# A change to a kernel

A Trainium2 kernel in raw Bass. Each change is traced through the code before it is run; then its result is given, and at the end why.

## The inputs

From the reference program:

~~~python
D_MODEL = 1024
BATCH = 1
SEQ = 256
DEPTH = 2
N_A_LAYERS = DEPTH // 2
N_B_LAYERS = DEPTH - N_A_LAYERS
A_HEADS = 8
A_DK = 128
A_DV = 128
A_KEY_W = A_HEADS * A_DK
A_VAL_W = A_HEADS * A_DV
A_CONV_CH = 2 * A_KEY_W + A_VAL_W
A_IN_W = A_CONV_CH + A_VAL_W + 2 * A_HEADS
CONV_W = 4
CHUNK = 64
B_HEADS = 8
B_DH = 128
B_W = B_HEADS * B_DH
MOBA_BLOCK = 256
MOBA_TOPK = 3
Q_SUB = 32
N_BUCKETS = 32
MAX_DIST = 2048
EPS = 1e-6
N_MIXERS = 2
RET_HEADS = 4
RET_QK_DIM = D_MODEL // RET_HEADS
RET_V_DIM = 2 * D_MODEL // RET_HEADS
RET_QK_WIDTH = RET_HEADS * RET_QK_DIM
RET_WIDTH = RET_HEADS * RET_V_DIM
ROPE_BASE = 10000.0
ATT_HEADS = 16
ATT_HEAD_DIM = 2 * D_MODEL // ATT_HEADS
ATT_WIDTH = ATT_HEADS * ATT_HEAD_DIM
LEFT_CHUNKS = 8
BAND = (LEFT_CHUNKS + 1) * CHUNK
MAX_REL = 2 * CHUNK
N_RET_LAYERS = (DEPTH + 1) // 2
N_ATT_LAYERS = DEPTH // 2
_drawn_inputs = setup_inputs
def setup_inputs(seed=0):
    out = dict(first_inputs(seed))
    for name, value in second_inputs(seed + 1).items():
        if name != "x":
            out[name + "_2"] = value
    return out
def setup_inputs(seed=0):
    import zlib
    import numpy as np
    out = dict(_drawn_inputs(seed))
    spreads = {}
    factors = {'a_norm_g': 4.999,
     'a_out_norm_g': 8.0,
     'kv_norm_g': 8.0,
     'b_norm_g': 8.0,
     'rel_bias': 2.736,
     'final_norm_g': 4.723,
     'att_q_g_2': 7.877,
     'att_k_g_2': 7.725}
    for name, (base, spread) in spreads.items():
        noise = np.random.default_rng([zlib.crc32(name.encode()), seed]).standard_normal(out[name].shape)
        drawn = base * np.exp(spread * noise) if base else spread * noise
        out[name] = jnp.asarray(drawn.astype(out[name].dtype))
    for name, factor in factors.items():
        out[name] = (out[name] * factor).astype(out[name].dtype)
    return out
~~~

## The kernel

This version passes the check below. Parts that the changes do not touch are left out, as marked.

~~~python
import numpy as np
import concourse.bass as bass
from concourse import mybir
from contextlib import ExitStack
P = 128
S = 256
D = 1024
KT = D // P
HEADS = 8
DH = 128
EPS = 1e-6
F32 = mybir.dt.float32
F32R = mybir.dt.float32r
I32 = mybir.dt.int32
U8 = mybir.dt.uint8
ALU = mybir.AluOpType
ACT = mybir.ActivationFunctionType
AX = mybir.AxisListType
NEG = -1e30
COLS = {}
_at = 0
for _name, _n in (("a_norm", 8), ("kv_norm", 8), ("b_norm", 8), ("final_norm", 8), ("norm2", 16), ("ret_gn", 16),
# ... lines 23 to 26 left out
N_COLS = _at
C_IDENT, C_CAUSAL, C_STRICT, C_ONEHOT, N_CONST = 0, 128, 256, 384, 640
LEVELS = 7
N_CHUNKS = 112
RAW = 3
UNITS = 4
ADA_UNITS = 48
JOB_OUT_A, JOB_B, JOB_OUT_B, JOB_C, JOB_OUT_C, JOB_D, JOB_OUT_D, N_JOBS = 16, 20, 36, 40, 64, 68, 100, 104
def chunks_of(job):
    if job < JOB_OUT_C:
        return [job]
    if job < JOB_D:
        return [JOB_OUT_C + 2 * (job - JOB_OUT_C) + h for h in range(2)]
    if job < JOB_OUT_D:
        return [job + 4]
    return [JOB_OUT_D + 4 + 2 * (job - JOB_OUT_D) + h for h in range(2)]
def two_blocks(nc, x_in, wts, ada_w, cols_in, const_in, lmask_in, w_ab, rel_b, rel_d, dtab, pos, out,
               scr_b, scr_d):
    ctx = ExitStack()
    with ctx:
        def sb(name, shape, dt=F32):
            return ctx.enter_context(nc.sbuf_tensor(name, shape, dt))
        def sem(name):
            return ctx.enter_context(nc.semaphore(name))
# ... lines 51 to 59 left out
        cols = sb("columns", [P, N_COLS])
        cst = sb("cst", [P, N_CONST])
        ones = sb("ones", [P, P])
        epsc = sb("epsc", [P, 2])
        mod = sb("mod", [P, 48])
# ... lines 65 to 67 left out
        ident = cst[:, C_IDENT:C_IDENT + P]
# ... lines 69 to 71 left out
        def col(name, k=0):
            return cols[:, COLS[name] + k:COLS[name] + k + 1]
        def A(at, *shape, parts=P):
            n = int(np.prod(shape))
            v = ar[0:parts, at:at + n]
            if len(shape) == 2:
                v = v.rearrange("p (a b) -> p a b", a=shape[0])
            if len(shape) == 3:
                v = v.rearrange("p (a b c) -> p a b c", a=shape[0], b=shape[1])
            return v
# ... lines 82 to 100 left out
        ada_sum = sb("ada_sum", [P, 6, P])
# ... lines 102 to 104 left out
        bias_at = 0
# ... lines 106 to 111 left out
        ts = A(16384, 2, 384)
        pt = A(17152, 2, 384)
# ... lines 114 to 125 left out
        rcol = sb("rcol", [16, 1])
        ps = [ctx.enter_context(nc.psum_tensor(f"ps{i}", [P, 512], F32)) for i in range(8)]
        pj = [ps[0], ps[1]]
        ssb = ps[2]
        def v2(b, w=S):
            return b[:, :].rearrange("p (a b) -> p a b", b=w)
        def group_banks(g):
            return (ps[0], ps[1], ps[7], ps[2]) if g % 2 else (ps[3], ps[4], ps[5], ps[6])
        x_in_sem = sem("x_in")
        cols_in_sem = sem("cols_in")
        const_in_sem = sem("const_in")
        ab_in_sem = sem("ab_in")
        rel_in_sem = sem("rel_in")
# ... lines 139 to 148 left out
        ss_read_sem = sem("ss_read")
# ... lines 150 to 192 left out
        ada_used_sem = sem("ada_used")
        ada_mul_sem = sem("ada_mul")
        ada_step_sem = sem("ada_step")
        mod_ok_sem = sem("mod_ok")
# ... lines 197 to 207 left out
        pT_ok_sem = sem("pT_ok")
        pT_v_sem = sem("pT_v")
# ... lines 210 to 252 left out
        def _(pool):
# ... lines 254 to 266 left out
            def ada_unit(u):
                b = ring[:, u % 2, :, :]
                pool.wait_ge(ada_in[u % 2], 16 * (u // 2 + 1))
                pool.tensor_tensor(b, b, sil[:, :].unsqueeze(2).to_broadcast([P, KT, P]), ALU.mult).then_inc(ada_step_sem, 1)
                pool.wait_ge(ada_step_sem, 3 * u + 1)
                pool.tensor_tensor(b[:, 0:4, :], b[:, 0:4, :], b[:, 4:8, :], ALU.add).then_inc(ada_step_sem, 1)
                pool.wait_ge(ada_step_sem, 3 * u + 2)
                pool.tensor_tensor(b[:, 0:2, :], b[:, 0:2, :], b[:, 2:4, :], ALU.add).then_inc(ada_step_sem, 1)
                pool.wait_ge(ada_step_sem, 3 * u + 3)
                if u >= 6:
                    pool.wait_ge(ada_used_sem, u - 5)
                pool.tensor_tensor(ada_sum[:, u % 6, :], b[:, 0, :], b[:, 1, :], ALU.add).then_inc(ada_mul_sem, 1)
            pool.wait_ge(bias_sb_sem, 1)
            pool.dma_start(scr_b.rearrange("p h t -> h p t"), fb[0:8, :].unsqueeze(1).to_broadcast([8, P, 512])).then_inc(scr_out_sem, 16)
# ... lines 281 to 290 left out
            pool.wait_ge(rel_d_in_sem, 16)
            pool.tensor_scalar(fb[:, 0:127], fb[:, 127:254], 0.0, fb[:, 127:128], ALU.mult, ALU.add).then_inc(boot_sem, 1)
            pool.tensor_scalar(fb[:, 384:512], fb[:, 255:383], 0.0, fb[:, 383:384], ALU.mult, ALU.add).then_inc(boot_sem, 1)
            pool.wait_ge(boot_sem, 2)
            pool.dma_start(scr_d.rearrange("p h t -> h p t"), fb[:, :].unsqueeze(1).to_broadcast([16, P, 512])).then_inc(scr_out_sem, 16)
# ... lines 296 to 309 left out
        def _(pe):
            own_ss = [0]
            def mm(o, l, r, start, stop, skip=True):
                return pe.matmul(o, l, r, start=start, stop=stop, skip_group_check=skip)
            def job(J, form, hi, lo, ready=None):
                bank = v2(pj[J % 2])
                pe.wait_ge(bank_free[J % 2], J // 2)
                cs = chunks_of(J)
                for n, c in enumerate(cs):
                    for half in range(2):
                        unit = 2 * c + half
                        pe.wait_ge(lo_ok_sem, unit + 1)
                        for kk in range(4):
                            k = 4 * half + kk
                            kx = 8 * n + k
                            if ready is not None and k % 2 == 0 and n == 0:
                                pe.wait_ge(h_ok_sem, ready + k // 2 + 1)
                            for t in range(2):
                                w = slice(t * P, t * P + P)
                                for a, (ws, hs) in enumerate(((whi, hi), (whi, lo), (wlo, hi))):
                                    first = n == 0 and k == 0 and t == 0 and a == 0
                                    last = n == len(cs) - 1 and k == KT - 1 and a == 2
                                    if form == "T":
                                        m = mm(bank[:, t, :], ws[:, unit % UNITS, kk, w], hs[:, kx, :], first, last)
                                    else:
                                        m = mm(bank[:, t, :], hs[:, kx, w], ws[:, unit % UNITS, kk, :], first, last)
                        m.then_inc(w_units_sem, 1)
            def sums(src, n, width, cnt_sem, cnt):
                pe.wait_ge(ss_read_sem, own_ss[0])
                for t in range(n):
                    if cnt_sem is not None:
                        pe.wait_ge(cnt_sem, cnt(t))
                    m = mm(ssb[:, 0:width], ones[:, :], src(t), t == 0, t == n - 1)
                m.then_inc(ss_ok_sem, 1)
                own_ss[0] += 1
            def ada(n):
                pe.wait_ge(mod_ok_sem, n)
                for u in range(6 * n, 6 * n + 6):
                    pe.wait_ge(ada_mul_sem, u + 1)
                    mm(ps[7][:, u % 6:u % 6 + 1], ada_sum[:, u % 6, :], ones[:, 0:1], True, True).then_inc(ada_used_sem, 1)
            pe.wait_ge(ones_ok_sem, 6)
            sums(lambda t: xsq_a[:, t, :], 8, S, sq_ok_sem, lambda t: t // 2 + 1)
            pe.wait_ge(const_in_sem, 16)
            def turn_values(i):
                pe.wait_ge(vsil_ok_sem, i + 1)
                pe.wait_ge(vb_ok_sem, i)
                for n in range(4):
                    m = pe.transpose(ps[3][:, n * P:n * P + P], vsil[:, n // 2, (n % 2) * P:(n % 2) * P + P], ident)
                m.then_inc(vT_ok_sem, 1)
            def key_sums(i):
                sums(lambda t: sq_a[:, 2:4, :], 1, 512, qk_sq_sem, lambda t: 2 * i + 2)
            for i in range(4):
# ... lines 362 to 373 left out
                if i == 0:
# ... lines 375 to 378 left out
                    pe.wait_ge(rel_in_sem, 16)
                    mm(ps[4][0:8, 0:S], A(8192, 8, parts=32), onehot, True, True).then_inc(bias_ps_sem, 1)
                job(3 * i + 2, "T", hhi, hlo)
                sums(lambda t: sq_a[:, 0:2, :], 1, 512, qk_sq_sem, lambda t: 2 * i + 1)
# ... lines 383 to 402 left out
            def keys_turned(c, b0, b1):
                for h in range(8):
                    m = pe.transpose((b0 if h < 4 else b1)[:, (h % 4) * P:(h % 4) * P + P], kh[:, h, c * P:c * P + P], ident)
                m.then_inc(kT_ok_sem, 1)
            pe.wait_ge(ss_read_sem, own_ss[0])
            keys_turned(1, ps[2], ps[7])
            pe.wait_ge(vb_ok_sem, 4)
            groups = [(0, 0), (0, 4), (1, 0), (1, 4)]
            for g, (c, h0) in enumerate(groups):
# ... lines 412 to 415 left out
                if g > 1:
                    pe.wait_ge(nt_ok_sem, max(g - 1, 0))
                sc = slice(c * P, c * P + P)
                gb = group_banks(g)
# ... lines 420 to 433 left out
            for lv in range(LEVELS):
                n = 1 << lv
                for g in range(4):
# ... lines 437 to 439 left out
                    for m4 in range(4):
                        blk = 4 * g + m4
                        T = tt[:, blk, :].rearrange("p (a two b) -> p a two b", two=2, b=n)[:, :, 0, :]
# ... lines 443 to 445 left out
                for g in range(4):
                    b = ps[2 + g]
                    if lv:
                        pe.wait_ge(u_ok_sem, max(4 * (lv - 1) + g + 1, 0))
                    pe.wait_ge(pe_v_sem, 4 * lv + g + 1)
                    for m4 in range(4):
# ... lines 452 to 454 left out
                for g in range(4):
                    b = ps[6 + g % 2]
                    k = 4 * lv + g
                    pe.wait_ge(t_ok_sem, k + 1)
                    pe.wait_ge(u_ok_sem, max(k - 1, 0))
                    for m4 in range(4):
                        m = pe.transpose(b[:, m4 * P:m4 * P + P], tt[:, 4 * g + m4, :], ident)
# ... lines 462 to 489 left out
            for i in range(4):
                b = ps[4 + i % 2]
                pe.wait_ge(vn1v_sem, i // 2 + 1)
                pe.wait_ge(o_split_sem, max(i - 1, 0))
                for n in range(2):
                    h = 2 * i + n
# ... lines 496 to 502 left out
                job(J, "T", ohi, olo)
            def x_sums(n):
                sums(lambda t: xsq[:, t, :], 8, S, sq_ok_sem, lambda t: 4 * n + t // 2 + 1)
            def attend(J0, pairs, soft0, o0, h_q, h_kv, normed, ready, extra):
                def turn(i):
                    pe.wait_ge(p_soft_sem, soft0 + i + 1)
                    for hh in range(2):
                        pe.wait_ge(pT_v_sem, 2 * (soft0 + i) + hh)
                        for a, c0 in enumerate((256, 0, 128)):
                            m = pe.transpose(ps[5][:, a * P:a * P + P], ts[:, hh, c0:c0 + P], ident)
                        m.then_inc(pT_ok_sem, 1)
                def mix(i):
                    pe.wait_ge(pT_v_sem, 2 * (soft0 + i) + 2)
                    Jv = J0 + 4 * i + 3
                    pe.wait_ge(bank_free[Jv % 2], Jv // 2 + 1)
                    pe.wait_ge(o_split_sem, o0 + i)
                    for hh in range(2):
                        mm(ps[6][:, hh * S:hh * S + S], vs[:, 0, hh * P:hh * P + P], pt[:, hh, 0:256], hh == 0, False)
                        m = mm(ps[6][:, hh * S + P:hh * S + S], vs[:, 1, hh * P:hh * P + P], pt[:, hh, 256:384], False, hh == 1)
                    m.then_inc(o_ok_sem, 1)
                for i in range(pairs):
                    J = J0 + 4 * i
                    job(J, "T", *h_q, ready=ready[0] if i == 0 else None)
                    job(J + 1, "T", *h_kv, ready=ready[1] if i == 0 else None)
                    if i:
                        turn(i - 1)
                    extra(i, 0)
                    if normed:
                        sums(lambda t: sqb[:, 0:2, :], 1, 512, qk_sq_sem, lambda t: 8 + 2 * i + 1)
                    job(J + 2, "T", *h_q)
                    if i:
                        mix(i - 1)
                    extra(i, 1)
                    if normed:
                        sums(lambda t: sqb[:, 2:4, :], 1, 512, qk_sq_sem, lambda t: 8 + 2 * i + 2)
                    job(J + 3, "S", *h_kv)
                    if normed:
                        pe.wait_ge(qk_ok_sem, 8 + 2 * i + 2)
                    else:
                        for b in range(2):
                            pe.wait_ge(bank_free[b], J // 2 + 1)
                    pe.wait_ge(t_soft_sem, 2 * (soft0 + i))
                    for hh in range(2):
                        mm(ps[3 + hh][:, 0:256], qn[:, hh, P:S], kn[:, hh, :], True, False)
                        m = mm(ps[3 + hh][:, 256:384], qn[:, hh, 0:P], kn[:, hh, 0:P], False, True)
                        m.then_inc(s_ok_sem, 1)
                turn(pairs - 1)
                mix(pairs - 1)
            x_sums(1)
            def ada_b(i, part):
                if part and i in (1, 2):
                    ada(i - 1)
            attend(JOB_B, 4, 0, 4, (ohi[:, 8:16, :], olo[:, 8:16, :]), (hhi, hlo), False, (4, 8), ada_b)
            pe.wait_ge(o_split_sem, 8)
            for J in range(JOB_OUT_B, JOB_C):
                job(J, "T", ohi, olo)
            x_sums(2)
            ada(2)
            x_sums(3)
            def mix_c(h):
                for Jv in (JOB_C + 6 * h + 4, JOB_C + 6 * h + 5):
                    pe.wait_ge(bank_free[Jv % 2], Jv // 2 + 1)
                pe.wait_ge(sd_ok_sem, h + 1)
                pe.wait_ge(o_split_sem, 8 + h)
                for t in range(4):
                    b = ps[3 + t // 2]
                    c0 = (t % 2) * S
                    mm(b[:, c0:c0 + S], vs[:, 0, t * P:t * P + P], sd[:, 0:256], t % 2 == 0, False)
                    m = mm(b[:, c0 + P:c0 + S], vs[:, 1, t * P:t * P + P], sd[:, 256:384], False, t % 2 == 1)
                m.then_inc(o_ok_sem, 1)
            def sums_c(h):
                sums(lambda t: sq4[:, t, :], 4, S, o_sq_sem, lambda t: 4 + h + 1)
            for h in range(4):
                J = JOB_C + 6 * h
                job(J, "T", hhi, hlo, ready=12 if h == 0 else None)
                if h:
                    mix_c(h - 1)
                    ada(2 + h)
                job(J + 1, "T", hhi, hlo)
                job(J + 2, "T", hhi, hlo)
                if h:
                    sums_c(h - 1)
                pe.wait_ge(rope_ok_sem, 2 * h + 2)
                pe.wait_ge(sd_ok_sem, h)
                for kt in range(2):
                    mm(ps[5][:, 0:256], kn[:, kt, 0:P], qn[:, kt, :], kt == 0, False)
                    m = mm(ps[5][:, 256:384], kn[:, kt, P:S], qn[:, kt, P:S], False, kt == 1)
                m.then_inc(sc_ok_sem, 1)
                job(J + 3, "T", hhi, hlo)
                job(J + 4, "S", hhi, hlo)
                job(J + 5, "S", hhi, hlo)
            mix_c(3)
            sums_c(3)
            ada(6)
            pe.wait_ge(o_split_sem, 12)
            for J in range(JOB_OUT_C, JOB_D):
                job(J, "T", ohi, olo)
            x_sums(4)
            def ada_d(i, part):
                if part and i == 6:
                    ada(7)
            attend(JOB_D, 8, 4, 12, (hhi, hlo), (hhi, hlo), True, (16, 16), ada_d)
            pe.wait_ge(o_split_sem, 20)
            for J in range(JOB_OUT_D, N_JOBS):
                job(J, "T", ohi, olo)
        @block.scalar
        def _(act):
            ss_n = [0]
            def ln_exp_set():
                act.add_instruction(mybir.InstLoadActFuncSet(name=nc.get_next_instruction_name(), act_func_set_id=6, ins=[], outs=[]))
            def high(c):
                if c >= N_CHUNKS:
                    return
                for half in range(2):
                    unit = 2 * c + half
                    act.wait_ge(raw_in[c % RAW], 16 * (c // RAW + 1))
                    act.wait_ge(w_units_sem, max(unit + 1 - UNITS, 0))
                    act.wait_ge(lo_ok_sem, max(unit + 1 - UNITS, 0))
                    act.activation(whi[:, unit % UNITS, :, :], raw[:, c % RAW, 4 * half:4 * half + 4, :], ACT.Copy).then_inc(hi_ok_sem, 1)
            def at_job(J):
                for c in chunks_of(J):
                    high(c + 1)
                act.wait_ge(w_units_sem, 2 * chunks_of(J)[-1] + 2)
            def bank(J):
                return v2(pj[J % 2])
            def bank_taken(e, J):
                e.wait_ge(bank_free[J % 2], J // 2 + 1)
            def rsqrt(dst, width, scale):
                ss_n[0] += 1
                act.wait_ge(ss_ok_sem, ss_n[0])
                act.activation(dst, ssb[:, 0:width] if len(dst.shape) == 2 else v2(ssb), ACT.Ln, scale=scale, bias=epsc[:, 0:1]).then_inc(ss_read_sem, 1)
                act.wait_ge(ss_read_sem, ss_n[0])
                act.activation(dst, dst, ACT.Exp, scale=-0.5).then_inc(rs_ok_sem, 1)
            def split_h(prep, src, dst):
                for t in range(4):
                    act.wait_ge(hf_ok_sem, 8 * prep + 2 * t + 2)
                    act.activation(dst[:, 2 * t:2 * t + 2, :], src[:, 2 * t:2 * t + 2, :], ACT.Copy).then_inc(hh_ok_sem, 1)
            def square_x(J0):
                for n in range(4):
                    J = J0 + n
                    for c in chunks_of(J):
                        high(c + 1)
                    bank_taken(act, J)
                    act.activation(xsq[:, 2 * n:2 * n + 2, :], x[:, 2 * n:2 * n + 2, :], ACT.Square).then_inc(sq_ok_sem, 1)
# ... lines 647 to 654 left out
            act.wait_ge(cols_in_sem, 16)
            act.activation(sil[:, :], cols[:, COLS["cond"]:COLS["cond"] + KT], ACT.Silu).then_inc(sil_ok_sem, 1)
            for i in range(4):
                for k in range(3):
                    J = 3 * i + k
                    at_job(J)
                    act.wait_ge(conv_ok_sem, max(6 * (i - 1) + 2 * k + 2, 0))
                    act.activation(pre[:, 2 * k:2 * k + 2, 3:259], bank(J), ACT.Copy).then_inc(bank_free[J % 2], 1)
                    if k == 0 and i:
                        rsqrt(rs_a[:, 2:4, :], 512, 1.0)
# ... lines 665 to 700 left out
            def gate_z(J):
                i = J - 12
                act.wait_ge(w_units_sem, 2 * J + 2)
                act.activation(zt[:, 2 * i:2 * i + 2, :], bank(J), ACT.Silu).then_inc(bank_free[J % 2], 1)
            for lv in range(LEVELS):
                for g in range(4):
                    act.wait_ge(p_ok_sem, 4 * lv + g + 1)
                    act.activation(pp[:, g, :], ps[2 + g][:, 0:256], ACT.Copy).then_inc(pe_v_sem, 1)
                for g in range(4):
                    act.wait_ge(ut_ok_sem, 4 * lv + g + 1)
                    act.activation(uu[:, 4 * g:4 * g + 4, :], v2(ps[6 + g % 2], P), ACT.Copy).then_inc(u_ok_sem, 1)
                if lv in (1, 4):
                    high(15 + lv // 4)
# ... lines 714 to 716 left out
            for g in range(2):
                act.wait_ge(un_ok_sem, g + 1)
                act.activation(vn0[:, 4 * g:4 * g + 4, :], v2(ps[2 + g], P), ACT.Copy).then_inc(vn_ok_sem, 1)
            for g in range(2):
                act.wait_ge(wt_ok_sem, g + 1)
                act.activation(wt_[:, 4 * g:4 * g + 4, :], v2(ps[4 + g], P), ACT.Copy).then_inc(wv_sem, 1)
            for g in range(2):
                act.wait_ge(vn1_ok_sem, g + 1)
                act.activation(vn1[:, 4 * g:4 * g + 4, :], v2(ps[2 + g], P), ACT.Copy).then_inc(vn1v_sem, 1)
            for i in range(4):
                p2 = slice(2 * (i % 2), 2 * (i % 2) + 2)
                act.wait_ge(o_ok_sem, i + 1)
                act.activation(osq[:, p2, :], v2(ps[4 + i % 2]), ACT.Square).then_inc(o_sq_sem, 1)
                act.wait_ge(o_split_sem, max(i - 1, 0))
                rsqrt(ors[:, p2, :], 512, 1.0 / DH)
            square_x(JOB_OUT_A)
            def attend(J0, pairs, soft0, v0, normed):
                def soft(i):
                    si = soft0 + i
                    for hh in range(2):
                        act.wait_ge(m_ok_sem, 2 * si + hh + 1)
                        for a, (c0, c1) in enumerate(((0, 256), (256, 384))):
                            k = 2 * hh + a
                            m = act.activation(ts[:, hh, c0:c1], ts[:, hh, c0:c1], ACT.Exp, bias=sm[:, 0, k:k + 1], accum_out=sm[:, 1, k:k + 1])
                        m.then_inc(e_soft_sem, 1)
                def turned(i):
                    for hh in range(2):
                        act.wait_ge(pT_ok_sem, 2 * (soft0 + i) + hh + 1)
                        act.activation(pt[:, hh, :], ps[5][:, 0:384], ACT.Copy).then_inc(pT_v_sem, 1)
                def split_c(J):
                    for c in chunks_of(J):
                        high(c + 1)
                for i in range(pairs):
                    J = J0 + 4 * i
                    split_c(J)
                    if i:
                        if normed:
                            ln_exp_set()
                        soft(i - 1)
                    for k, (raw_, to) in enumerate(((qraw, qn), (kraw, kn))):
                        if k:
                            split_c(J + 1)
                        act.wait_ge(w_units_sem, 2 * chunks_of(J + k)[-1] + 2)
                        if normed:
                            act.activation(sqb[:, 2 * k:2 * k + 2, :], bank(J + k), ACT.Square).then_inc(qk_sq_sem, 1)
                            act.wait_ge(qk_ok_sem, max(8 + 2 * (i - 1) + k + 1, 0))
                            act.activation(raw_[:, :, :], bank(J + k), ACT.Copy).then_inc(bank_free[(J + k) % 2], 1)
                        else:
                            act.wait_ge(s_ok_sem, 2 * (soft0 + i))
                            act.activation(to[:, :, :], bank(J + k), ACT.Copy).then_inc(bank_free[(J + k) % 2], 1)
                    if i:
                        turned(i - 1)
                    if normed:
                        if i == 0:
                            ln_exp_set()
                        rsqrt(rsb[:, 0:2, :], 512, 1.0 / DH)
                    split_c(J + 2)
                    split_c(J + 3)
                    if normed:
                        rsqrt(rsb[:, 2:4, :], 512, 1.0 / DH)
                    act.wait_ge(w_units_sem, 2 * chunks_of(J + 2)[-1] + 2)
                    act.activation(zs[:, 2 * (i % 2):2 * (i % 2) + 2, :], bank(J + 2), ACT.Silu).then_inc(bank_free[J % 2], 1)
                    act.wait_ge(w_units_sem, 2 * chunks_of(J + 3)[-1] + 2)
                    act.wait_ge(o_ok_sem, v0 + i)
                    act.activation(vs[:, :, 0:256], bank(J + 3), ACT.Copy).then_inc(bank_free[(J + 3) % 2], 1)
                ln_exp_set()
                soft(pairs - 1)
                turned(pairs - 1)
# ... lines 785 to 800 left out
            for h in range(5):
                J = JOB_C + 6 * h
# ... lines 803 to 834 left out
        def _(dve):
            steps = [0]
            def own(ins):
                steps[0] += 1
                ins.then_inc(dve_own_sem, 1)
            rs_n = [0]
            def low(c):
                if c >= N_CHUNKS:
                    return
                for half in range(2):
                    unit = 2 * c + half
                    dve.wait_ge(hi_ok_sem, unit + 1)
                    dve.tensor_tensor(wlo[:, unit % UNITS, :, :], raw[:, c % RAW, 4 * half:4 * half + 4, :],
                                      whi[:, unit % UNITS, :, :].bitcast(F32), ALU.subtract).then_inc(lo_ok_sem, 1)
            def lows(J):
                for c in chunks_of(J):
                    low(c + 1)
            def sums_done(J):
                dve.wait_ge(w_units_sem, 2 * chunks_of(J)[-1] + 2)
            def bank(J):
                return v2(pj[J % 2])
            def next_rs():
                rs_n[0] += 1
                dve.wait_ge(rs_ok_sem, rs_n[0])
            def wide(v, n):
                return v.unsqueeze(1).to_broadcast([P, n, v.shape[-1]])
            def prepare(prep, gain, shift, f, rs, hi, lo):
                def lo_part(p):
                    dve.wait_ge(hh_ok_sem, 4 * prep + p + 1)
                    r = slice(2 * p, 2 * p + 2)
                    dve.tensor_tensor(lo[:, r, :], f[:, r, :], hi[:, r, :].bitcast(F32), ALU.subtract).then_inc(h_ok_sem, 1)
                dve.wait_ge(h_ok_sem, 4 * prep)
                for t in range(KT):
                    m = dve.scalar_tensor_tensor(out=f[:, t, :], in0=x[:, t, :], scalar=gain(t), in1=rs, op0=ALU.mult, op1=ALU.mult)
                    if shift is not None:
                        own(m)
                        dve.wait_ge(dve_own_sem, steps[0])
                        m = dve.tensor_scalar(f[:, t, :], f[:, t, :], shift(t), None, ALU.add)
                    m.then_inc(hf_ok_sem, 1)
                    if t >= 3 and t % 2:
                        lo_part(t // 2 - 1)
                lo_part(3)
            def split_o(src, tile, n):
                dve.wait_ge(dve_own_sem, steps[0])
                r = slice(tile, tile + n)
                own(dve.tensor_copy(ohi[:, r, :], src))
                dve.wait_ge(dve_own_sem, steps[0])
                return dve.tensor_tensor(olo[:, r, :], src, ohi[:, r, :].bitcast(F32), ALU.subtract)
# ... lines 883 to 886 left out
            def conv(i, k, dst):
                dve.wait_ge(qk_ok_sem, max(2 * i - 1 if k == 0 else 2 * i, 0))
                for t in range(2):
                    tile = 8 * k + 2 * i + t
                    u = pre[:, 2 * k + t, :]
                    own(dve.tensor_scalar(dst[:, t, :], u[:, 3:259], col("conv", 4 * tile + 3), None, ALU.mult))
                    for j in (2, 1, 0):
                        dve.wait_ge(dve_own_sem, steps[0])
                        m = dve.scalar_tensor_tensor(out=dst[:, t, :], in0=u[:, j:j + S], scalar=col("conv", 4 * tile + j), in1=dst[:, t, :], op0=ALU.mult, op1=ALU.add)
                        if j:
                            own(m)
                    m.then_inc(conv_ok_sem, 1)
            def take_mod(i):
                dve.wait_ge(ada_used_sem, 6 * i + 6)
                a0 = COLS["ada_b"] + 6 * i
                dve.tensor_tensor(mod[:, 6 * i:6 * i + 6], ps[7][:, 0:6], cols[:, a0:a0 + 6], ALU.add).then_inc(mod_ok_sem, 1)
            def take_values(i):
                dve.wait_ge(vT_ok_sem, i + 1)
                for n in range(4):
                    h, c = 2 * i + n // 2, n % 2
                    m = dve.tensor_scalar(vb[:, 8 * c + h, :], ps[3][:, n * P:n * P + P], hc[:, 1, 8 * c + h:8 * c + h + 1], None, ALU.mult)
                m.then_inc(vb_ok_sem, 1)
            def l2_normalised(i, n):
                to, sc = ((qh, DH ** -0.5), (kh, 1.0))[n]
                next_rs()
                dve.scalar_tensor_tensor(out=to[:, 2 * i:2 * i + 2, :], in0=raw_a[:, 2 * n:2 * n + 2, :], scalar=sc, in1=rs_a[:, 2 * n:2 * n + 2, :], op0=ALU.mult, op1=ALU.mult).then_inc(qk_ok_sem, 1)
            dve.wait_ge(ones_ok_sem, 6)
            for i in range(4):
                for k in range(3):
                    J = 3 * i + k
# ... lines 917 to 932 left out
                    if k == 1 and i == 0:
                        dve.wait_ge(ab_ok_sem, 1)
                        own(dve.tensor_scalar(rt16[:, 0, :], ps[3][0:16, 0:S], cols[0:16, COLS["rows"]:COLS["rows"] + 1], None, ALU.add))
                        dve.wait_ge(dve_own_sem, steps[0])
                        dve.scalar_tensor_tensor(out=rt16[:, 1, :], in0=rt16[:, 0, :], scalar=-1.0, in1=rt16[:, 0, :], op0=ALU.mult, op1=ALU.max).then_inc(rows_ok_sem, 1)
                        dve.wait_ge(bias_ps_sem, 1)
                        dve.tensor_copy(fb[0:8, 0:S], ps[4][0:8, 0:S]).then_inc(bias_sb_sem, 1)
# ... lines 940 to 954 left out
            def keys_by_position(c, to, w, b0, b1):
                dve.wait_ge(kT_ok_sem, 2 - c)
                for h in range(8):
                    m = dve.tensor_scalar(to[:, h, :], (b0 if h < 4 else b1)[:, (h % 4) * P:(h % 4) * P + P], w[:, h:h + 1], None, ALU.mult)
                m.then_inc(kcol_ok_sem, 1)
# ... lines 960 to 992 left out
            for lv in range(LEVELS):
# ... lines 994 to 996 left out
                for g in range(4):
                    dve.wait_ge(tp_ok_sem, 4 * lv + g + 1)
                    T = tt[:, 4 * g:4 * g + 4, :].rearrange("p g c -> p (g c)").rearrange("p (a two b) -> p a two b", two=2, b=n)[:, :, 0, :]
# ... lines 1000 to 1011 left out
            def add_x(J0, gate=None):
                for n in range(4):
                    J = J0 + n
                    lows(J)
                    sums_done(J)
                    if gate is None:
                        dve.tensor_tensor(x[:, 2 * n:2 * n + 2, :], bank(J), x[:, 2 * n:2 * n + 2, :], ALU.add).then_inc(bank_free[J % 2], 1)
                    else:
                        for t in range(2):
                            k = 2 * n + t
                            m = dve.scalar_tensor_tensor(out=x[:, k, :], in0=bank(J)[:, t, :], scalar=mod[:, gate + k:gate + k + 1], in1=x[:, k, :], op0=ALU.mult, op1=ALU.add)
                        m.then_inc(bank_free[J % 2], 1)
            def attend(J0, pairs, soft0, bias, normed, modded):
                def scores_in(i):
                    si = soft0 + i
                    for hh in range(2):
                        dve.wait_ge(s_ok_sem, 2 * si + hh + 1)
                        dve.wait_ge(pT_ok_sem, max(2 * si + hh - 1, 0))
                        own_ts = dve.scalar_tensor_tensor(out=ts[:, hh, :], in0=ps[3 + hh][:, 0:384], scalar=DH ** -0.5, in1=bias[:, 2 * i + hh, :], op0=ALU.mult, op1=ALU.add)
                        own_ts.then_inc(t_soft_sem, 1)
                        dve.wait_ge(t_soft_sem, 2 * si + hh + 1)
                        for a, (c0, c1) in enumerate(((0, 256), (256, 384))):
                            m = dve.tensor_reduce(sm[:, 0, 2 * hh + a:2 * hh + a + 1], ts[:, hh, c0:c1], AX.X, ALU.max, negate=True)
                        m.then_inc(m_ok_sem, 1)
                def scale_p(i):
                    for hh in range(2):
                        dve.wait_ge(e_soft_sem, 2 * (soft0 + i) + hh + 1)
                        dve.wait_ge(p_soft_sem, soft0 + i)
                        own(dve.reciprocal(sm[:, 2, 2 * hh:2 * hh + 2], sm[:, 1, 2 * hh:2 * hh + 2]))
                        dve.wait_ge(dve_own_sem, steps[0])
                        for a, (c0, c1) in enumerate(((0, 256), (256, 384))):
                            m = dve.tensor_scalar(ts[:, hh, c0:c1], ts[:, hh, c0:c1], sm[:, 2, 2 * hh + a:2 * hh + a + 1], None, ALU.mult)
                    m.then_inc(p_soft_sem, 1)
                def finish(i):
                    dve.wait_ge(o_ok_sem, soft_o + i + 1)
                    dve.wait_ge(o_split_sem, soft_o + i)
                    dve.wait_ge(bank_free[J0 % 2], (J0 + 4 * i + 2) // 2 + 1)
                    own(dve.tensor_tensor(of[:, :, :], v2(ps[6]), zs[:, 2 * (i % 2):2 * (i % 2) + 2, :], ALU.mult))
                    split_o(of[:, :, :], 2 * i, 2).then_inc(o_split_sem, 1)
                soft_o = 4 if not normed else 12
                for i in range(pairs):
                    J = J0 + 4 * i
                    lows(J)
                    if i:
                        scores_in(i - 1)
                        scale_p(i - 1)
                    lows(J + 1)
                    lows(J + 2)
                    if normed:
                        next_rs()
                        dve.wait_ge(s_ok_sem, 2 * (soft0 + i))
                        dve.scalar_tensor_tensor(out=qn[:, :, :], in0=qraw[:, :, :], scalar=col("att_q"), in1=rsb[:, 0:2, :], op0=ALU.mult, op1=ALU.mult).then_inc(qk_ok_sem, 1)
                    lows(J + 3)
                    if normed:
                        next_rs()
                        dve.scalar_tensor_tensor(out=kn[:, :, :], in0=kraw[:, :, :], scalar=col("att_k"), in1=rsb[:, 2:4, :], op0=ALU.mult, op1=ALU.mult).then_inc(qk_ok_sem, 1)
                    if i:
                        finish(i - 1)
                    if i in modded:
                        take_mod(modded[i])
                scores_in(pairs - 1)
                scale_p(pairs - 1)
                finish(pairs - 1)
            add_x(JOB_OUT_A)
            next_rs()
            prepare(1, lambda t: col("b_norm", t), None, hf, rsb[:, 0, :], ohi[:, 8:16, :], olo[:, 8:16, :])
            prepare(2, lambda t: col("kv_norm", t), None, hf, rsb[:, 0, :], hhi, hlo)
            dve.wait_ge(bias_ok_sem, 32)
            attend(JOB_B, 4, 0, A(bias_at, 8, 384), False, {2: 0, 3: 1})
            add_x(JOB_OUT_B)
            next_rs()
            for t in range(KT):
                m = dve.scalar_tensor_tensor(out=x[:, t, :], in0=x[:, t, :], scalar=col("final_norm", t), in1=rsb[:, 0, :], op0=ALU.mult, op1=ALU.mult)
                if t % 2:
                    m.then_inc(xn_ok_sem, 1)
            take_mod(2)
            dve.wait_ge(mod_ok_sem, 3)
            def scaled_gain(l):
                own(dve.scalar_tensor_tensor(out=gsc[:, 8 * l:8 * l + 8], in0=mod[:, 24 * l + 8:24 * l + 16], scalar=1.0, in1=cols[:, COLS["norm2"] + 8 * l:COLS["norm2"] + 8 * l + 8], op0=ALU.add, op1=ALU.mult))
            scaled_gain(0)
            dve.wait_ge(dve_own_sem, steps[0])
            dve.wait_ge(pos_in_sem, 16)
# ... lines 1094 to 1115 left out
            dve.wait_ge(dve_own_sem, steps[0])
            dve.tensor_scalar(tr2, tr2, lim, -lim, ALU.min, ALU.max).then_inc(fin_rope_sem, 1)
            next_rs()
            prepare(3, lambda t: gsc[:, t:t + 1], lambda t: mod[:, t:t + 1], hf, rsb[:, 0, :], hhi, hlo)
            dve.wait_ge(fin_rope_sem, 2)
            dve.wait_ge(dtab_in_sem, 16)
            def finish_c(h):
                next_rs()
                dve.wait_ge(o_split_sem, 8 + h)
                for b in range(2):
                    if b:
                        dve.wait_ge(dve_own_sem, steps[0])
                    own(dve.tensor_tensor(of[:, :, :], v2(ps[3 + b]), wide(rsb[:, 0, :], 2), ALU.mult))
                    dve.wait_ge(dve_own_sem, steps[0])
                    for t in range(2):
                        k = 2 * b + t
                        own(dve.scalar_tensor_tensor(out=of[:, t, :], in0=of[:, t, :], scalar=col("ret_gn", 4 * h + k), in1=zs_c[:, 4 * (h % 2) + k, :], op0=ALU.mult, op1=ALU.mult))
                    m = split_o(of[:, :, :], 4 * h + 2 * b, 2)
                    if b == 0:
                        own(m)
                m.then_inc(o_split_sem, 1)
            for h in range(4):
                J = JOB_C + 6 * h
                for k, to in enumerate((qn, kn)):
# ... lines 1140 to 1144 left out
                    dve.tensor_tensor(rt2[:, :, :], bank(J + k), wide(sint, 2), ALU.mult).then_inc(bank_free[(J + k) % 2], 1)
                    dve.wait_ge(dve_own_sem, steps[0])
                    dve.wait_ge(bank_free[(J + k) % 2], (J + k) // 2 + 1)
                    dve.tensor_tensor(to[:, 0, :], rt1[:, 0, :], rt2[:, 1, :], ALU.subtract)
                    dve.tensor_tensor(to[:, 1, :], rt2[:, 0, :], rt1[:, 1, :], ALU.add).then_inc(rope_ok_sem, 1)
                lows(J + 2)
                lows(J + 3)
                dve.wait_ge(sc_ok_sem, h + 1)
                dve.wait_ge(o_ok_sem, 8 + h)
                dve.tensor_tensor(sd, ps[5][:, 0:384], dmat[:, h, :], ALU.mult).then_inc(sd_ok_sem, 1)
                lows(J + 4)
                if h:
                    finish_c(h - 1)
                    take_mod(2 + h)
                lows(J + 5)
            finish_c(3)
            take_mod(6)
            dve.wait_ge(mod_ok_sem, 7)
            add_x(JOB_OUT_C, gate=16)
            scaled_gain(1)
            dve.wait_ge(dve_own_sem, steps[0])
            next_rs()
            prepare(4, lambda t: gsc[:, 8 + t:9 + t], lambda t: mod[:, 24 + t:25 + t], hf, rsb[:, 0, :], hhi, hlo)
            dve.wait_ge(bias_ok_sem, 96)
            dve.wait_ge(boot_sem, 4)
            attend(JOB_D, 8, 4, A(bias_at, 16, 384), True, {6: 7})
            dve.wait_ge(mod_ok_sem, 8)
            add_x(JOB_OUT_D, gate=40)
def shape_tables():
    import math
    cst = np.zeros((P, N_CONST), np.float32)
    cst[:, C_IDENT:C_IDENT + P] = np.eye(P)
    j, i = np.arange(P)[:, None], np.arange(P)[None, :]
    cst[:, C_CAUSAL:C_CAUSAL + P] = np.where(i >= j, 0, NEG)
    cst[:, C_STRICT:C_STRICT + P] = np.where(i > j, -1, 0)
    n = np.arange(S)
    nf = np.maximum(n, 1).astype(np.float32)
    large = 16 + (np.log(nf / np.float32(16)) / np.float32(math.log(2048 / 16)) * np.float32(16)).astype(np.int32)
    bucket = np.where(n < 16, n, np.minimum(large, 31))
    for t in range(S):
        cst[bucket[S - 1 - t], C_ONEHOT + t] = 1
    lmask = np.zeros((P, LEVELS, 64), np.int32)
    for lv in range(LEVELS):
        w = 1 << lv
        left = [c for c in range(P) if (c // w) % 2 == 0]
        for k, c in enumerate(left):
            lmask[c // (2 * w) * 2 * w + w:c // (2 * w) * 2 * w + 2 * w, lv, k] = 1
    dtab = np.zeros((P, 4, 384), np.float32)
    lg = np.log(1.0 - 2.0 ** (-5.0 - np.arange(4, dtype=np.float64)))
    jj, ii = np.arange(S)[:, None], np.arange(S)[None, :]
    for h in range(4):
        full = np.where(jj // 64 <= ii // 64, np.exp(lg[h] * np.abs(ii - jj)), 0) / 16
        dtab[:, h, 0:256] = full[0:P]
        dtab[:, h, 256:384] = full[P:, P:]
    inv = (1.0 / (np.float32(10000.0) ** (np.arange(0, 256, 2, dtype=np.float32) / np.float32(256)))).astype(np.float32)
    return cst, lmask.reshape(P, LEVELS * 64), dtab, inv
def laid_out(z):
    def split(w, rows0, cols0):
        return w[rows0:rows0 + D, cols0:cols0 + 256].reshape(KT, P, 256).transpose(1, 0, 2).reshape(P, KT * 256)
# ... lines 1204 to 1221 left out
        for c0 in (256 * h, 1024 + 256 * h, 4096 + 512 * h, 4096 + 512 * h + 256, 2048 + 512 * h, 2048 + 512 * h + 256):
# ... lines 1223 to 1228 left out
        for c0 in (0, 2048, 6144, 4096):
# ... lines 1230 to 1233 left out
    ada = []
# ... lines 1235 to 1237 left out
    def down(v):
        return v.reshape(-1, P).T
# ... lines 1240 to 1244 left out
    cols = np.concatenate([down(z["a_norm_g"][0]), down(z["kv_norm_g"]), down(z["b_norm_g"][0]), down(z["final_norm_g"]),
                           down(z["norm_g_2"].reshape(-1)), down(z["ret_gn_g_2"][0]), down(z["att_q_g_2"][0]),
                           down(z["att_k_g_2"][0]), down(z["a_out_norm_g"][0]), conv, down(z["c_2"][0]),
                           down(z["ada_b_2"].reshape(-1)), rows, inv[:, None]], axis=1)
# ... lines 1249 to 1261 left out
def kernel(**inputs):
# ... lines 1263 to 1267 left out
    aps = [nc.dram_tensor(k, v.shape, mybir.dt.from_np(v.dtype), kind="ExternalInput").ap() for k, v in arrays.items()]
    out = nc.dram_tensor("out_t", (P, KT, S), F32, kind="ExternalOutput").ap()
    scr_b = nc.dram_tensor("bias_rows_b", (P, 8, 512), F32, kind="Internal").ap()
    scr_d = nc.dram_tensor("bias_rows_d", (P, 16, 512), F32, kind="Internal").ap()
# ... lines 1272 to 1277 left out
~~~

## The check

Each version is built for the chip and then run in the instruction-level simulator with its race detector on. The run must end, and the outputs must be finite and agree with the reference within bounds. A version can fail by a data race, a semaphore race, a deadlock, NaN or inf, wrong values, a read of memory that it has not written, or a refusal by the build. The simulator fills memory that was never written with NaN and refuses most reads of bytes that still belong to an earlier tile.

## Change 1, to the kernel above

~~~diff
--- before.py
+++ after.py
@@ -129,6 +129,8 @@
         ssb = ps[2]
         def v2(b, w=S):
             return b[:, :].rearrange("p (a b) -> p a b", b=w)
+        def turned_bank(hh):
+            return ps[7][:, P:4 * P] if hh else ps[5][:, 0:3 * P]
         def group_banks(g):
             return (ps[0], ps[1], ps[7], ps[2]) if g % 2 else (ps[3], ps[4], ps[5], ps[6])
         x_in_sem = sem("x_in")
@@ -342,11 +344,11 @@
                     m = mm(ssb[:, 0:width], ones[:, :], src(t), t == 0, t == n - 1)
                 m.then_inc(ss_ok_sem, 1)
                 own_ss[0] += 1
-            def ada(n):
-                pe.wait_ge(mod_ok_sem, n)
-                for u in range(6 * n, 6 * n + 6):
-                    pe.wait_ge(ada_mul_sem, u + 1)
-                    mm(ps[7][:, u % 6:u % 6 + 1], ada_sum[:, u % 6, :], ones[:, 0:1], True, True).then_inc(ada_used_sem, 1)
+            def ada(u):
+                if u % 6 == 0 and u >= 12:
+                    pe.wait_ge(mod_ok_sem, max(u // 6 - 1, 0))
+                pe.wait_ge(ada_mul_sem, u + 1)
+                mm(ps[7][:, u % 12:u % 12 + 1], ada_sum[:, u % 6, :], ones[:, 0:1], True, True).then_inc(ada_used_sem, 1)
             pe.wait_ge(ones_ok_sem, 6)
             sums(lambda t: xsq_a[:, t, :], 8, S, sq_ok_sem, lambda t: t // 2 + 1)
             pe.wait_ge(const_in_sem, 16)
@@ -507,9 +509,10 @@
                 def turn(i):
                     pe.wait_ge(p_soft_sem, soft0 + i + 1)
                     for hh in range(2):
-                        pe.wait_ge(pT_v_sem, 2 * (soft0 + i) + hh)
+                        if soft0 + i:
+                            pe.wait_ge(pT_v_sem, 2 * (soft0 + i) - 1 + hh)
                         for a, c0 in enumerate((256, 0, 128)):
-                            m = pe.transpose(ps[5][:, a * P:a * P + P], ts[:, hh, c0:c0 + P], ident)
+                            m = pe.transpose(turned_bank(hh)[:, a * P:a * P + P], ts[:, hh, c0:c0 + P], ident)
                         m.then_inc(pT_ok_sem, 1)
                 def mix(i):
                     pe.wait_ge(pT_v_sem, 2 * (soft0 + i) + 2)
@@ -523,19 +526,21 @@
                 for i in range(pairs):
                     J = J0 + 4 * i
                     job(J, "T", *h_q, ready=ready[0] if i == 0 else None)
+                    extra(J)
                     job(J + 1, "T", *h_kv, ready=ready[1] if i == 0 else None)
+                    extra(J + 1)
                     if i:
                         turn(i - 1)
-                    extra(i, 0)
                     if normed:
                         sums(lambda t: sqb[:, 0:2, :], 1, 512, qk_sq_sem, lambda t: 8 + 2 * i + 1)
                     job(J + 2, "T", *h_q)
+                    extra(J + 2)
                     if i:
                         mix(i - 1)
-                    extra(i, 1)
                     if normed:
                         sums(lambda t: sqb[:, 2:4, :], 1, 512, qk_sq_sem, lambda t: 8 + 2 * i + 2)
                     job(J + 3, "S", *h_kv)
+                    extra(J + 3)
                     if normed:
                         pe.wait_ge(qk_ok_sem, 8 + 2 * i + 2)
                     else:
@@ -549,15 +554,17 @@
                 turn(pairs - 1)
                 mix(pairs - 1)
             x_sums(1)
-            def ada_b(i, part):
-                if part and i in (1, 2):
-                    ada(i - 1)
+            def ada_b(J):
+                if J >= 24:
+                    ada(J - 24)
             attend(JOB_B, 4, 0, 4, (ohi[:, 8:16, :], olo[:, 8:16, :]), (hhi, hlo), False, (4, 8), ada_b)
             pe.wait_ge(o_split_sem, 8)
             for J in range(JOB_OUT_B, JOB_C):
                 job(J, "T", ohi, olo)
+                ada(J - 24)
             x_sums(2)
-            ada(2)
+            ada(16)
+            ada(17)
             x_sums(3)
             def mix_c(h):
                 for Jv in (JOB_C + 6 * h + 4, JOB_C + 6 * h + 5):
@@ -572,14 +579,19 @@
                 m.then_inc(o_ok_sem, 1)
             def sums_c(h):
                 sums(lambda t: sq4[:, t, :], 4, S, o_sq_sem, lambda t: 4 + h + 1)
+            def ada_c(J):
+                if J >= JOB_C + 3:
+                    ada(J - 25)
             for h in range(4):
                 J = JOB_C + 6 * h
                 job(J, "T", hhi, hlo, ready=12 if h == 0 else None)
+                ada_c(J)
                 if h:
                     mix_c(h - 1)
-                    ada(2 + h)
                 job(J + 1, "T", hhi, hlo)
+                ada_c(J + 1)
                 job(J + 2, "T", hhi, hlo)
+                ada_c(J + 2)
                 if h:
                     sums_c(h - 1)
                 pe.wait_ge(rope_ok_sem, 2 * h + 2)
@@ -589,18 +601,22 @@
                     m = mm(ps[5][:, 256:384], kn[:, kt, P:S], qn[:, kt, P:S], False, kt == 1)
                 m.then_inc(sc_ok_sem, 1)
                 job(J + 3, "T", hhi, hlo)
+                ada_c(J + 3)
                 job(J + 4, "S", hhi, hlo)
+                ada_c(J + 4)
                 job(J + 5, "S", hhi, hlo)
+                ada_c(J + 5)
             mix_c(3)
             sums_c(3)
-            ada(6)
+            for u in range(39, 42):
+                ada(u)
             pe.wait_ge(o_split_sem, 12)
             for J in range(JOB_OUT_C, JOB_D):
                 job(J, "T", ohi, olo)
             x_sums(4)
-            def ada_d(i, part):
-                if part and i == 6:
-                    ada(7)
+            def ada_d(J):
+                if 84 <= J < 90:
+                    ada(J - 42)
             attend(JOB_D, 8, 4, 12, (hhi, hlo), (hhi, hlo), True, (16, 16), ada_d)
             pe.wait_ge(o_split_sem, 20)
             for J in range(JOB_OUT_D, N_JOBS):
@@ -742,7 +758,7 @@
                 def turned(i):
                     for hh in range(2):
                         act.wait_ge(pT_ok_sem, 2 * (soft0 + i) + hh + 1)
-                        act.activation(pt[:, hh, :], ps[5][:, 0:384], ACT.Copy).then_inc(pT_v_sem, 1)
+                        act.activation(pt[:, hh, :], turned_bank(hh), ACT.Copy).then_inc(pT_v_sem, 1)
                 def split_c(J):
                     for c in chunks_of(J):
                         high(c + 1)
@@ -899,7 +915,7 @@
             def take_mod(i):
                 dve.wait_ge(ada_used_sem, 6 * i + 6)
                 a0 = COLS["ada_b"] + 6 * i
-                dve.tensor_tensor(mod[:, 6 * i:6 * i + 6], ps[7][:, 0:6], cols[:, a0:a0 + 6], ALU.add).then_inc(mod_ok_sem, 1)
+                dve.tensor_tensor(mod[:, 6 * i:6 * i + 6], ps[7][:, 6 * (i % 2):6 * (i % 2) + 6], cols[:, a0:a0 + 6], ALU.add).then_inc(mod_ok_sem, 1)
             def take_values(i):
                 dve.wait_ge(vT_ok_sem, i + 1)
                 for n in range(4):
@@ -1077,13 +1093,14 @@
             prepare(1, lambda t: col("b_norm", t), None, hf, rsb[:, 0, :], ohi[:, 8:16, :], olo[:, 8:16, :])
             prepare(2, lambda t: col("kv_norm", t), None, hf, rsb[:, 0, :], hhi, hlo)
             dve.wait_ge(bias_ok_sem, 32)
-            attend(JOB_B, 4, 0, A(bias_at, 8, 384), False, {2: 0, 3: 1})
+            attend(JOB_B, 4, 0, A(bias_at, 8, 384), False, {2: 0})
             add_x(JOB_OUT_B)
             next_rs()
             for t in range(KT):
                 m = dve.scalar_tensor_tensor(out=x[:, t, :], in0=x[:, t, :], scalar=col("final_norm", t), in1=rsb[:, 0, :], op0=ALU.mult, op1=ALU.mult)
                 if t % 2:
                     m.then_inc(xn_ok_sem, 1)
+            take_mod(1)
             take_mod(2)
             dve.wait_ge(mod_ok_sem, 3)
             def scaled_gain(l):
~~~

### Trace

1. The diff, in order.
- `turned_bank(hh)`: `ps[5][:, 0:384]` or `ps[7][:, 128:512]`.
- PE `ada(u)`: one unit per call, column `u % 12` of `ps[7]`; `mod_ok_sem` is waited on only at `u % 6 == 0 and u >= 12`.
- PE `turn`: writes `turned_bank(hh)`; its `pT_v_sem` wait is loosened by one.
- PE `attend`: `extra(J)` follows each job.
- `ada_b`, OUT_B, `ada_c`, the three units after C, `ada_d`: new places for units 0 to 47.
- ACT `turned`: reads `turned_bank(hh)`.
- DVE `take_mod`: reads `ps[7]` columns `6*(i%2)` to `+6`; `take_mod(1)` moves behind the final norm.

2. Shapes. `ps[7]` is 512 fp32 columns, one 2 KiB bank. The ada columns are 0 to 11 and the transposes fill 128 to 511, three times 128, so no bytes overlap and nothing leaves the bank. ACT and DVE may read PSUM and PE may write it. `turned_bank` is defined before the engine blocks that call it.

3. Unit coverage. Block B: `J >= 24` gives J=24..35, u=0..11. OUT_B: J=36..39, u=12..15. Then 16 and 17. Block C: J=43..63, u=18..38, then 39 to 41. Block D: J=84..89, u=42..47. Each of the 48 units runs once and in order, so `ada_sum[:, u % 6]` and the Pool wait `u - 5` keep their meaning.

4. Could a `mod_ok_sem` wait stop everything? u=12 waits for 1: `take_mod(0)` at i=2 of B needs `ada_used_sem` 6, reached at J=29. u=18 (J=43) waits for 2: `take_mod(1)` needs 12, reached at J=35, and sits before the preparation that job 40 needs. u=24 (J=49) waits for 3, done before C. u=30 (J=55) waits for 4: `take_mod(3)` at h=1 needs 24, and u=23 falls on J=48. u=36 (J=61) waits for 5: `take_mod(4)` at h=2 needs 30, and u=29 falls on J=54. u=42 (J=84) waits for 6, and DVE has already reached 7. `take_mod(5)` at h=3 needs 36 (J=60), `take_mod(6)` needs 42, `take_mod(7)` at J0+24=92 needs 48 (J=89). No cycle shows in the printed lines. The calls of `ada_unit` are partly left out, so Pool's placing of them is not judged.

5. Column reuse. u=12 overwrites column 0 only after `mod_ok_sem` 1, when group 0 has been read; u=18 overwrites column 6 after 2. The values taken are the right ones, and `take_mod(1)` comes before `mod_ok_sem` 3 is demanded.

6. The loosened `turn` wait. For si=0 there is none: `ps[5]` and `ps[7]` were last read in block A, whose output jobs come between. For si=1, hh=0 waits for 1, so ACT has read the earlier `ps[5]`; hh=1 waits for 2, so it has read the earlier `ps[7]`. For si=11 the values are 21 and 22. The first `turn` of D waits for 7 and 8. The transposes therefore do not overwrite unread results. `pt` is rewritten after `pT_ok_sem`, whose transposes follow the previous `mix` in PE order; the Trainium skill (TensorE: Matmul & The Clock Gate) says matmuls complete in program order, so that closes.

7. Accumulation bits. The ada matmul has start True and clears the bank's written bits. Every product in `ps[7]` here is single-shot, and clearing bits does not alter data, so no partial sum is lost.

8. Is ACT's read of `ps[7]` ordered against the next ada write to that bank? Trip i=1 of B, J=24. PE runs job 25, `ada(1)`, `turn(0)`, job 26, `ada(2)`, `mix(0)`. The hh=1 transposes fire `pT_ok_sem` 2, and ACT then runs `act.activation(pt[:, hh, :], turned_bank(hh), ACT.Copy)` on `ps[7]`. Before `ada(2)`, job 26 waits for `bank_free[0]` 13, given by ACT's copy of job 24, ahead of `turned(0)`. Its weights need `lo_ok_sem` for chunk 26; `high(26)` comes from `split_c(J + 1)`, also ahead of `turned(0)`, and the DVE subtraction from `lows(J + 1)`. `ada(2)` itself waits only for `ada_mul_sem` 3 from Pool. The first `pT_v_sem` wait is in `mix(0)`, after `ada(2)`. So PE may write column 2 while ACT reads columns 128 to 511 of the same bank, on all partitions.

9. Does the disjointness of columns save it? The Trainium skill's PSUM page says two engines on one bank and quadrant at once collide whatever the addresses, including a TensorE write against a reader at disjoint columns, and that guarding must be by bank. So step 8 is a bank conflict that no semaphore orders. The 48 matmuls of job 26 make an overlap in time unlikely, but that is no ordering.

10. DVE against PE. At i=2, J=28, `take_mod(0)` follows `finish(1)`, which needs `mix(1)`. After `mix(1)` PE runs job 31 and then `ada(7)`, writing column 7. Job 31 needs `lows(J + 2)`, earlier on DVE, and `bank_free` from job 29; `ada(7)` does not wait for `mod_ok_sem`, since 7 % 6 is not 0. The DVE read of columns 0 to 5 and this PE write share the bank unordered. The old `ada(1)` began with `pe.wait_ge(mod_ok_sem, 1)`, which covered exactly this.

11. Block D repeats step 8: at J=84, `turn(3)` is followed by a `sums` that waits for `qk_sq_sem` 17, an ACT square ahead of `turned(3)`, then by job 86 and `ada(44)`. The ordering `ss_read_sem` wait comes only in the next `sums`.

12. Weighing. Counts, columns and values hold together and no deadlock shows. What remains is same-bank sharing of `ps[7]`: first `ada(2)` against `turned(0)`, then `ada(7)` against `take_mod(0)`. The forecast is a PSUM bank conflict reported as a race. The doubt is whether the detector judges by bank and by ordering, or by bytes or by actual overlap; in the latter cases the version would probably pass.

Verdict before the run: it fails with a data race (chance of passing: 36 in 100).

### Result

The version failed with a data race.

~~~text
PsumBankConflict: PSUM bank conflict (core 0): PE WRITE(ps7) and the earlier Activation READ(ps7) both use PSUM bank 7, partitions 0-31, and nothing orders them: the earlier instruction is Activation instruction #229 and engine PE is only synchronized with Activation instructions through #226.
Prior Instruction I-8504 : ACT Activation wait:S[pT_ok]>=2 out=[dt.float32@arena_set+17536:[[18432, 128], [1, 384]]] in=[dt.float32@ps7_set+128:[[512, 128], [1, 384]], 0, 1, 0] func=ActivationFunctionType.Copy  update:S[pT_v]++1
Current Instruction I-3013 :  PE Matmult wait:S[ada_mul]>=3 out=[dt.float32@ps7_set+2:[[512, 128], [1, 1]]] in=[dt.float32@ones_set:[[128, 128], [1, 1]], dt.float32@ada_sum_set+256:[[768, 128], [1, 128]]] start_tensor_calc=True stop_tensor_calc=True tile_size=(128, 128) tile_position=(0, 0)  update:S[ada_used]++1
~~~

## Trying a fix

Step 8 found this: ACT's `turned_bank(1)` read of `ps7`, gated by `pT_ok>=2`, against PE's column 2 write, gated only by `ada_mul>=3`, in `ada(2)`. Step 10 names the sibling, the `take_mod` reads. The repair gives the transposes another bank (`ps[4]`, guarded by `p_soft_sem` and `mix`) and has each group wait for the previous `take_mod`.

~~~diff
--- before.py
+++ after.py
@@ -131,5 +131,5 @@
             return b[:, :].rearrange("p (a b) -> p a b", b=w)
         def turned_bank(hh):
-            return ps[7][:, P:4 * P] if hh else ps[5][:, 0:3 * P]
+            return ps[5 - hh][:, 0:3 * P]
         def group_banks(g):
             return (ps[0], ps[1], ps[7], ps[2]) if g % 2 else (ps[3], ps[4], ps[5], ps[6])
@@ -346,6 +346,6 @@
                 own_ss[0] += 1
             def ada(u):
-                if u % 6 == 0 and u >= 12:
-                    pe.wait_ge(mod_ok_sem, max(u // 6 - 1, 0))
+                if u % 6 == 0:
+                    pe.wait_ge(mod_ok_sem, u // 6)
                 pe.wait_ge(ada_mul_sem, u + 1)
                 mm(ps[7][:, u % 12:u % 12 + 1], ada_sum[:, u % 6, :], ones[:, 0:1], True, True).then_inc(ada_used_sem, 1)
@@ -1082,8 +1082,8 @@
                         next_rs()
                         dve.scalar_tensor_tensor(out=kn[:, :, :], in0=kraw[:, :, :], scalar=col("att_k"), in1=rsb[:, 2:4, :], op0=ALU.mult, op1=ALU.mult).then_inc(qk_ok_sem, 1)
+                    if i in modded:
+                        take_mod(modded[i])
                     if i:
                         finish(i - 1)
-                    if i in modded:
-                        take_mod(modded[i])
                 scores_in(pairs - 1)
                 scale_p(pairs - 1)
@@ -1094,5 +1094,5 @@
             prepare(2, lambda t: col("kv_norm", t), None, hf, rsb[:, 0, :], hhi, hlo)
             dve.wait_ge(bias_ok_sem, 32)
-            attend(JOB_B, 4, 0, A(bias_at, 8, 384), False, {2: 0})
+            attend(JOB_B, 4, 0, A(bias_at, 8, 384), False, {2: 0, 3: 1})
             add_x(JOB_OUT_B)
             next_rs()
@@ -1101,5 +1101,4 @@
                 if t % 2:
                     m.then_inc(xn_ok_sem, 1)
-            take_mod(1)
             take_mod(2)
             dve.wait_ge(mod_ok_sem, 3)
@@ -1170,8 +1169,9 @@
                 dve.wait_ge(o_ok_sem, 8 + h)
                 dve.tensor_tensor(sd, ps[5][:, 0:384], dmat[:, h, :], ALU.mult).then_inc(sd_ok_sem, 1)
+                if h:
+                    take_mod(2 + h)
                 lows(J + 4)
                 if h:
                     finish_c(h - 1)
-                    take_mod(2 + h)
                 lows(J + 5)
             finish_c(3)
~~~

Scores leave `ps[4]` before `p_soft_sem` rises, and `mix` waits for ACT's copy before new scores enter it. `ps[7]` then holds only ada columns, one group at a time. The tighter wait risks deadlock: `ada(6)` precedes `mix(1)`, so `take_mod(0)` must precede `finish(1)`; `ada(12)` needs its earlier take too. The printed order closes these. Pool's left-out unit placement is the main remaining risk. Chance of passing: 82 in 100.

The patched version passed the check.

The run passed: neither bank conflict nor deadlock was reported, on the simulator, not on a chip. The patch cures the fault. Both transposes keep separate banks, and the ada units stay spread over the jobs. It gives up the overlap between ada groups: PE holds each new group until DVE has read the last, so the two column sets are redundant. Whether `ada(24)` needs the earlier take depends on left-out ACT lines; that hunk was not tested alone.

## Why change 1 failed

The deciding rule is in the message and on the Trainium skill's PSUM page: disjoint columns of one bank and quadrant still conflict. Before the change the transposes stayed in `ps[5]`, and each batch in `ps[7]` began with a `mod_ok_sem` wait for the previous group. That page measured errors and wrong reads for a TensorE write against a reader, so on a chip an overlap in time can raise the collision error and corrupt the read; no such run of this kernel is shown.

The trace in hindsight. The forecast was right. Steps 8 and 9 decided it, and both hold.

The result settles step 12's doubt: the checker judges by bank and ordering, not bytes. Step 10's second conflict, `ada(7)` against `take_mod(0)`, was not reported, but the code supports it. In the patched version `ada(6)` waits for `mod_ok_sem` 1, so it is gone. Step 11's block D conflict is gone because the hh=1 transposes now use `ps[4]`. Step 12's list is incomplete: in the failing version no printed line orders `take_mod(1)`, placed behind the final norm, with `ada(16)`, or, in block C, `take_mod(3)` with `ada(24)`. Step 4 left Pool's placing of `ada_unit` open, on left-out lines; the patched version ran to its end with it unchanged.

To carry over. When a change puts a second product into free columns of a PSUM bank, or double-buffers by column within one, check that any two accesses by different engines to the same 32-partition quadrant of that bank, two reads included, are ordered by semaphores, directly or through a chain, whatever the columns.
